# A change to a kernel

A Trainium2 kernel in raw Bass. Each change is traced through the code before it is run; then its result is given, and at the end why.

## The inputs

From the reference program:

~~~python
D_MODEL = 2048
BATCH = 1
SEQ = 256
DEPTH = 1
MEM_LEN = 256
A_HEADS = 6
A_HEAD_DIM = 128
A_KV_RANK = 256
IDX_HEADS = 16
IDX_DIM = 64
TOPK_MAX = 256
Q_BLOCK = 128
B_HEADS = 12
B_KV_HEADS = 2
B_HEAD_DIM = 64
WINDOW = 128
BAND_BLOCK = 128
C_HEADS = 4
C_HEAD_DIM = 128
NUM_BUCKETS = 32
MAX_DISTANCE = 128
EPS = 1e-6
A_WIDTH = A_HEADS * A_HEAD_DIM
B_WIDTH = B_HEADS * B_HEAD_DIM
B_KV_WIDTH = B_KV_HEADS * B_HEAD_DIM
C_WIDTH = C_HEADS * C_HEAD_DIM
N_BRANCH = 3
IN_SIZES = (A_WIDTH, A_KV_RANK, IDX_HEADS * IDX_DIM, IDX_DIM, IDX_HEADS, A_WIDTH,
            B_WIDTH, B_KV_WIDTH, B_KV_WIDTH, B_WIDTH,
            C_WIDTH, C_WIDTH,
            N_BRANCH * D_MODEL)
IN_COLS = sum(IN_SIZES)
N_META = 16
POOL_WIDTH = D_MODEL // 2
POOL_WINDOWS = (2, 4, 8, 16)
N_POOL_GROUPS = len(POOL_WINDOWS)
POOL_GROUP_DIM = POOL_WIDTH // N_POOL_GROUPS
CONV_WIDTH = D_MODEL // 2
CONV_KERNEL = 31
D_FF = 4 * D_MODEL
IN_COLS_2 = POOL_WIDTH + 2 * CONV_WIDTH + 2 * D_MODEL
def setup_inputs(seed=0):
    out = dict(first_inputs(seed))
    for name, value in second_inputs(seed + 1).items():
        if name != "x":
            out[name + "_2"] = value
    return out
def setup_inputs(seed=0):
    import zlib
    import numpy as np
    out = dict(_drawn_inputs(seed))
    spreads = {}
    factors = {'norm_g': 2.907,
     'kv_norm_g': 8.0,
     'idx_k_ln_g': 4.277,
     'idx_k_ln_b': 7.786,
     'q_norm_a': 8.0,
     'k_norm_a': 8.0,
     'q_norm_b': 8.0,
     'k_norm_b': 8.0,
     'sinks_b': 200.0,
     'mem_norm_g': 8.0,
     'q_norm_c': 8.0,
     'k_norm_c': 8.0,
     'gate_bias': 8.0,
     'b_dw_2': 200.0,
     'conv_ln_b_2': 200.0,
     'meta_2': 6.211,
     'g_pre_mix_2': 8.0,
     'pool_scale_2': 8.0,
     'conv_ln_g_2': 64.0,
     'g_post_mix_2': 8.0,
     'g_pre_mlp_2': 8.0,
     'g_post_mlp_2': 8.0}
    for name, (base, spread) in spreads.items():
        noise = np.random.default_rng([zlib.crc32(name.encode()), seed]).standard_normal(out[name].shape)
        drawn = base * np.exp(spread * noise) if base else spread * noise
        out[name] = __import__('jax').numpy.asarray(drawn.astype(out[name].dtype))
    for name, factor in factors.items():
        out[name] = (out[name] * factor).astype(out[name].dtype)
    return out
~~~

## The kernel

This version passes the check below. Parts that the changes do not touch are left out, as marked.

~~~python
import math
from contextlib import ExitStack
import numpy as np
import concourse.bass as bass
from concourse import mybir
F32 = mybir.dt.float32
F32R = mybir.dt.float32r
ALU = mybir.AluOpType
ACT = mybir.ActivationFunctionType
AX = mybir.AxisListType.X
P = 128
D = 2048
KT = D // P
T = 256
META = 16
# ... lines 16 to 30 left out
ROW = 512
SLAB = 4
STAGES = 8
COPIES = 16
PAIRS = 4
# ... lines 36 to 63 left out
class Chain:
    def __init__(self, eng, sem):
        self.eng, self.sem, self.n, self.term = eng, sem, 0, 0
    def __call__(self, ins):
        ins.then_inc(self.sem, 1)
        self.n += 1
        self.eng.wait_ge(self.sem, self.n + self.term)
    def put(self, ins):
        ins.then_inc(self.sem, 1)
        self.n += 1
def repeat(eng, count, unroll, body, chain=None, links=0):
# ... lines 75 to 94 left out
    def __init__(self, steps, parts, unroll, by_tile=0, in_turns=0):
        self.steps, self.parts, self.unroll, self.by_tile = steps, parts, unroll, by_tile
# ... lines 97 to 100 left out
        self.S = len(self.pieces)
    def place(self, slab0, group0):
        self.slab0, self.group0 = slab0, group0
# ... lines 104 to 111 left out
def build(nc, A, out):
    ctx = ExitStack()
    with ctx:
        ctx.enter_context(nc.sbuf_tensor("arena", [P, 53200], F32))
        BASE = 16512
        def at(name, kb, shape, dt=F32):
            return nc.alloc_sbuf_tensor_at(name, shape, dt, offset=BASE + int(kb * KB))
        def sem(name):
            return ctx.enter_context(nc.semaphore(name))
# ... lines 121 to 123 left out
        stage_rows = at("stage_rows", 0, [P, STAGES, 2, ROW])
        high_rows = at("high_rows", 32, [P, PAIRS, 2, ROW], F32R)
        low_rows = at("low_rows", 48, [P, PAIRS, 2, ROW], F32R)
# ... lines 127 to 136 left out
        Z = 85
# ... lines 138 to 176 left out
        x_rows = at("x_rows", Z + 106, [P, 2, D])
        meta_in = at("meta_in", Z + 68, [META, D])
        meta_t = at("meta_t", Z + 76, [P, KT, META])
# ... lines 180 to 196 left out
        mix_gain = at("mix_gain", Z + 32, [P, D])
        gain_rows = at("gain_rows", Z + 40, [P, D])
# ... lines 199 to 204 left out
        aux = ctx.enter_context(nc.psum_tensor("aux", [P, 4, 512], F32))
# ... lines 206 to 212 left out
        sinks = small[:, 56:68]
# ... lines 214 to 223 left out
        landed = [sem(f"landed{s}") for s in range(STAGES)]
        issued, high_done, split_done, used, acc_free = sem("issued"), sem("high_done"), sem("split_done"), sem("used"), sem("acc_free")
        act_link, dve_link, pool_link = sem("act_link"), sem("dve_link"), sem("pool_link")
        S = {}
        def s(name):
            if name not in S:
                S[name] = sem(name)
            return S[name]
        starts = bucket_starts()
        A = {n: (v[0] if v.shape[0] == 1 else v) for n, v in A.items()}
# ... lines 234 to 303 left out
        jobs = {}
# ... lines 305 to 313 left out
        for w, b, slabs, before in (("w_up_a", 0, 3, 0), ("w_up_c", 2, 2, 3), ("w_up_b", 1, 3, 5)):
# ... lines 315 to 329 left out
        for q in range(4):
# ... lines 331 to 335 left out
            order.append((f"w_down{q}", Job(4, [Part(A["w_down_2"], 0, [2] * 8, None, ("f_ready", 8 * q), cols=ROW, stride=ROW, row0=q * KT, rows=f_pair)], 2, LAST if q == 3 else 0)))
        slab0 = group0 = 0
        for name, job in order:
            slab0, group0 = job.place(slab0, group0)
# ... lines 340 to 351 stand in the diff
            sp.dma_start((stage_rows if p.by_rows else stage)[:, slot, 0:kt, 0:p.cols], src.rearrange("(k p) n -> p k n", p=P)).then_inc(landed[slot], 16)
        def round_high(act, job, i, u, idx):
            n, n_static = job.slab(i, u, idx)
            p, _, k, kt, _ = job.pieces[idx]
            slot, pr = n_static % STAGES, n_static % PAIRS
            act.wait_ge(landed[slot], 16 * (n_static // STAGES + 1) + i * (16 * (job.unroll * job.S // STAGES)))
            if job is jobs["w_up_first"] and idx < 3:
                act.activation(first_high[:, idx], stage_rows[:, slot], ACT.Copy).then_inc(high_done, 1)
                return
# ... lines 361 to 366 stand in the diff
            slot, pr = n_static % STAGES, n_static % PAIRS
# ... lines 368 to 373 stand in the diff
                              high[:, pr, 0:kt, 0:p.cols].bitcast(F32), ALU.subtract).then_inc(split_done, 1)
        def stream(eng, split, name, body=None, chain=None, links=0, beside=None, lead=None, hold=0, at_once=False):
            job = jobs[name]
            tail = -(-PAIRS // job.S)
            def step(i, u, known):
                for idx, (_, part, _, _, last) in enumerate(job.pieces):
                    ahead = u * job.S + idx + PAIRS
                    at = (i * job.unroll + u) * job.S + idx if lead or hold else 0
# ... lines 382 to 385 left out
                    if hold and at >= job.steps * job.S - hold:
                        pass
                    elif known:
                        n = job.slab0 + i * job.unroll * job.S + ahead
                        if n < len(stream_of_slabs):
                            j2, s2, idx2 = stream_of_slabs[n]
                            split(eng, j2, s2 // j2.unroll, s2 % j2.unroll, idx2)
                    else:
                        split(eng, job, i, ahead // job.S, ahead % job.S)
                    if last and body and not at_once:
                        body(i, u, part)
                    if beside:
                        beside((i * job.unroll + u) * job.S + idx)
            count = job.steps - tail
            looped = 0 if beside or count // job.unroll < 2 else count // job.unroll * job.unroll
# ... lines 401 to 404 left out
        def by_tile(pe, job, i, u, between):
            pieces = list(enumerate(job.pieces))[-job.by_tile:]
            for t in range(2):
                for idx, (p, part, k0, kt, _) in pieces:
                    n, n_static = job.slab(i, u, idx)
                    pr = n_static % PAIRS
                    _, bank, _ = job.group(i, u, part)
                    if t == 0:
# ... lines 413 to 415 left out
                        pe.wait_ge(split_done, STAGES + n + 1)
# ... lines 417 to 430 left out
        def first_by_tile(pe, job, between):
            g, bank, _ = job.group(0, 0, 0)
            pe.wait_ge(acc_free, g + 1)
            for t in range(2):
                for idx in range(4):
                    n, n_static = job.slab(0, 0, idx)
                    p, _, k0, kt, _ = job.pieces[idx]
                    if t == 0:
                        pe.wait_ge(split_done, STAGES + n + 1)
# ... lines 440 to 443 left out
                    high_src, low_src = (first_high[:, idx], first_low[:, idx]) if idx < 3 else (high_rows[:, n_static % PAIRS], low_rows[:, n_static % PAIRS])
# ... lines 445 to 452 left out
        def multiply(pe, job, i, u, beside=None, between=None, first_slab=None):
            for idx, (p, part, k0, kt, last) in enumerate(job.pieces):
                if job.by_tile and i * job.unroll + u == job.steps - 1 and idx >= job.S - job.by_tile:
                    if idx == job.S - job.by_tile:
                        by_tile(pe, job, i, u, between)
                    continue
                if job is jobs["w_up_first"] and idx < 4:
                    if idx == 0:
                        first_by_tile(pe, job, between)
                    continue
# ... lines 463 to 466 left out
                pr = n_static % PAIRS
                by_k = first_slab if idx < 2 else None
                if p.ready and not by_k:
                    name, before = p.ready
# ... lines 471 to 476 stand in the diff
                    first, final = k0 + k == 0, last and k == kt - 1
                    high, low = (v[:, pr, k, 0:p.cols] for v in ((high_rows, low_rows) if p.by_rows else (w_high, w_low)))
# ... lines 479 to 484 left out
                for j in range(0 if p.rows else p.cols // P):
                    bk = acc[:, 2 * bank + j, :]
                    def tile(w, k):
                        return w[:, pr, k, j * P:(j + 1) * P]
                    if p.width:
# ... lines 490 to 496 left out
                        continue
# ... lines 498 to 505 left out
                if beside:
                    beside((i * job.unroll + u) * job.S + idx)
        def group_done(eng, job, i, u, part=0):
            g, bank, last = job.group(i, u, part)
            eng.wait_ge(used, PAIRS + last + 1)
# ... lines 511 to 513 left out
        def fold(dve, dst, banks):
            return dve.tensor_reduce(dst, banks.rearrange("p j (h t) -> p j t h", h=2), AX, ALU.add)
        block = ctx.enter_context(nc.Block())
        @block.sync
        def _(sp):
# ... lines 519 to 525 stand in the diff
                if name == "mem_kv":
                    xr = x_of_rows
                    for n in range(job.S):
                        if n == 0:
                            sp.dma_start(mem_t[:, 0, :], A["mem_t"][:, 0, :]).then_inc(s("mem_in0"), 16)
                        if n < 2:
                            for k in range(2):
                                if (n, k) == (0, 1):
                                    sp.dma_start(mem_t[:, 1, :], A["mem_t"][:, 1, :]).then_inc(s("mem_in5"), 16)
                                sp.dma_start(stage_rows[:, n, k, :], A["w_mem_kv"][k * P:(k + 1) * P, n * ROW:(n + 1) * ROW]).then_inc(s(f"first_in{n}") if k == 0 else landed[n], 16)
                            sp.sem_inc(issued, 1)
                        else:
                            load_slab(sp, job, 0, 0, n)
                        for c, lo, hi in MEM_AFTER.get(n, ()):
                            sp.dma_start(mem_t[:, lo:hi, :], A["mem_t"][:, lo:hi, :]).then_inc(s(f"mem_in{c}"), 16)
                        if n in X_AFTER:
                            for c in X_AFTER[n]:
                                cols = slice(c * 512, (c + 1) * 512)
                                sp.dma_start(x_in[:, :, cols], xr[:, cols].rearrange("(t p) d -> p t d", p=P)).then_inc(s("x_in"), 16)
                        if n == 9:
# ... lines 546 to 551 stand in the diff
                t, r = e // 4, e % 4
                sp.wait_ge(s("rows_ready"), e + 1)
                sp.dma_start(out[0, t * P:(t + 1) * P, r * ROW:(r + 1) * ROW], y_rows[:, t, r * ROW:(r + 1) * ROW]).then_inc(s("stored"), 16)
            sp.wait_ge(s("stored"), 16 * 8)
        @block.gpsimd
        def _(pool):
# ... lines 558 to 576 left out
            for r in range(P // COPIES):
                first = r * COPIES
                pool.wait_ge(used, PAIRS + jobs["early"].slab0 + READ_AT + 2 * r)
# ... lines 580 to 588 left out
            for h in range(A_HEADS):
# ... lines 590 to 592 left out
                pool.tensor_tensor(mk[:, 0:P], toep[:, h, P:T], work[:, 0:P], ALU.add).then_inc(s("masked"), 1)
                pool.tensor_tensor(mk[:, P:3 * P], toep[:, h, :], work[:, P:3 * P], ALU.add).then_inc(s("masked"), 1)
# ... lines 595 to 603 left out
            def load_bias(n):
# ... lines 605 to 610 left out
                pool.dma_start(bias_ring[:, n % 2, :], A["gate_bias"][cols].partition_broadcast(P)).then_inc(s(f"bias_in{n % 2}"), 16)
# ... lines 612 to 615 left out
            for n in range(6):
                load_bias(n)
            gated(3, late[:, L_CQ:L_CQ + 4, :], L_CGATE, 4)
# ... lines 619 to 627 stand in the diff
            for g in range(4):
                pool.wait_ge(s("glu_sig"), g + 1)
                v = glu[:, 2 * g:2 * g + 2, TAPS - 1 - META:]
                pool.tensor_tensor(v, v, gate[:, g % 2, :].rearrange("p (a t) -> p a t", a=2), ALU.mult).then_inc(s("glu_done"), 1)
            for q, g in enumerate(POOL_ORDER):
# ... lines 633 to 637 left out
                for r in range(g + 1):
                    dst = window[:, r % 2, :].rearrange("p (a t) -> p a t", a=2)
                    link(pool.tensor_tensor(dst[:, :, 2 * reach - 1:TM], src[:, :, 2 * reach - 1:TM], src[:, :, reach - 1:TM - reach], ALU.add))
                    src = dst
# ... lines 642 to 650 stand in the diff
                pool.wait_ge(s("row_squared"), e + 1)
                pool.tensor_tensor(v, v, gain_rows[:, r * ROW:(r + 1) * ROW], ALU.mult).then_inc(s("y_scaled"), 1)
        @block.scalar
        def _(act):
# ... lines 655 to 666 left out
            def high_unit(pair, gain, q, first):
                act.wait_ge(s("turned_pe"), q + 1)
                for a in range(2):
                    k = 2 * q + a
                    act.activation(pair[:, k, 0, :], aux[:, q % 4, a * T:(a + 1) * T], ACT.Copy, scale=column(gain, k)).then_inc(s("pair_high"), 1)
            def high_mem(k):
                act.activation(mem_pair[:, k, 0, :], mem_t[:, k, :], ACT.Copy, scale=column("mem_norm_g", k)).then_inc(s("pair_high"), 1)
# ... lines 674 to 687 left out
            for n in range(2):
                act.wait_ge(s(f"first_in{n}"), 16)
                act.activation(high_rows[:, n, 0, :], stage_rows[:, n, 0, :], ACT.Copy).then_inc(s("first_high"), 1)
# ... lines 691 to 694 left out
                act.activation(high_rows[:, n, 1, :], stage_rows[:, n, 1, :], ACT.Copy).then_inc(high_done, 1)
# ... lines 696 to 698 left out
            def mem_evacuate(step, dst):
                banks, group = group_done(act, jobs["mem_kv"], 0, 0, step)
                act.wait_ge(acc_free, 2 + group)
                for t in range(2):
                    act.activation(dst[:, t, :], banks[:, t, :], ACT.Copy).then_inc(s("mem_rows"), 1)
                act.wait_ge(s("mem_rows"), 2 * step + 2)
# ... lines 705 to 708 left out
            def beside_mem(n):
# ... lines 710 to 712 left out
                if n == 7:
                    act.wait_ge(s("input_squared"), 1)
# ... lines 715 to 721 stand in the diff
                    for q in (2 * (n - 11), 2 * (n - 11) + 1):
                        high_unit(hT, "norm_g", q, 8)
# ... lines 724 to 734 left out
            def square_steps(name, n):
                i = stages(SQUARE_AT[name], n, 0)
                if i is None:
# ... lines 738 to 771 left out
            def head_steps(name, n):
                unit = stages(TURN_AT[name], n, 0)
                if unit is not None:
# ... lines 775 to 784 left out
                    act.activation(dst, turned_banks[:, 0:w], ACT.Copy).then_inc(s("probs_copied"), len(unit))
                for h in stages(LOGITS_AT[name], n, 1) or ():
# ... lines 787 to 798 left out
                    if kind == "B":
                        for t in range(2):
                            act.activation(esink[:, b, t:t + 1], sinks[:, c:c + 1], ACT.Exp, bias=negmax[:, b, t:t + 1]).then_inc(s("sink_exps"), 1)
            def turned_keys(dst, bank, gain, turned, count, done):
                act.wait_ge(s(turned), count)
                act.activation(dst, aux[:, bank, :].rearrange("p (a t) -> p a t", a=2), ACT.Copy, scale=gain).then_inc(s(done), 1)
            def beside_early(n):
# ... lines 806 to 819 left out
                if n == 17:
                    for a in range(2):
                        act.activation(ckv_pair[:, a, 0, :], early[:, E_CKV + a, :], ACT.Copy, scale=column("kv_norm_g", a)).then_inc(s("ckv_high"), 1)
# ... lines 823 to 825 left out
            def kv_body(i, u, part):
# ... lines 827 to 832 left out
                for t in range(2):
                    act.activation(kv_rows[:, t, r * ROW:(r + 1) * ROW], banks[:, t, :], ACT.Copy, scale=rs_col("ckv", t)).then_inc(s("kv_rows"), 1)
                act.wait_ge(s("kv_rows"), 2 * r + 2)
                act.sem_inc(acc_free, 1)
            def bkv_body(i, u, part):
                banks, group = group_done(act, jobs["bkv"], 0, 0)
                act.wait_ge(acc_free, 2 + group)
                for t in range(2):
                    act.activation(bkv[:, t, :], banks[:, t, 0:2 * P], ACT.Copy).then_inc(s("bkv_rows"), 1)
# ... lines 842 to 848 left out
            def beside_late(name):
                def steps(n):
# ... lines 851 to 868 left out
                    if n == 55:
                        act.wait_ge(s("bk_turned"), 1)
                        act.activation(kT_b[:], aux[:, 1, 0:T], ACT.Copy, scale=k_gain[:, 2:3]).then_inc(s("kb_ready"), 1)
# ... lines 872 to 883 left out
            def silu(name, first, steps, gates, rounds, n):
                r = {0: 0, 1: 1, 4: 2}.get(n, rounds)
                if r < rounds:
                    if r == 0:
                        act.wait_ge(s("gate_used"), steps)
                    silu_step(first + r, gates, r)
            def gate_groups(name, n0, split_before, beside):
                def body(i, u, part):
                    if part == 1:
                        return
                    r = i * jobs[name].unroll + u
# ... lines 895 to 903 left out
            def high_turned(pair, q, bank, turned_sem, done):
                act.wait_ge(s(turned_sem), q + 1)
                act.activation(pair[:, 2 * q:2 * q + 2, 0, :], aux[:, bank, :].rearrange("p (a t) -> p a t", a=2), ACT.Copy).then_inc(s(done), 1)
            def high_scaled(pair, q, bank, first_col, gain, turned_sem, done):
                act.wait_ge(s(turned_sem), q + 1)
                for a in range(2):
                    k = 2 * q + a
                    act.activation(pair[:, k, 0, first_col:first_col + T], aux[:, bank, a * T:(a + 1) * T], ACT.Copy,
                                   scale=column(gain, k)).then_inc(s(done), 1)
            def merged_high(name, n):
                r = MERGED_AT[name].get(n)
                if r is not None:
                    for q in (2 * r, 2 * r + 1):
                        high_turned(merged_pair, q, q % 2, "merged_turned", "merged_high")
            def beside_up_b(n):
# ... lines 919 to 925 stand in the diff
                            act.wait_ge(s("meta_squared"), r)
                        act.activation(rstd[0:META, 0:ROW], meta_in[:, r * ROW:(r + 1) * ROW], ACT.Square,
# ... lines 928 to 934 left out
            def residual_squares(n):
                r = SQUARES_AT.get(n)
                if r is None:
# ... lines 938 to 945 left out
            def residual_high(name, n):
                r = RESIDUAL_AT[name].get(n)
                if r is not None:
# ... lines 949 to 966 left out
            def d_high(name, n):
# ... lines 968 to 972 left out
                act.activation(d_pair[:, 2 * g:2 * g + 2, 0, :], tmp[:, q % 2, 0:2 * T].rearrange("p (a t) -> p a t", a=2), ACT.Copy).then_inc(s("d_high"), 1)
            rounding("glu_in", glu_body, beside_values)
            rounding("pools", beside=lambda n: d_high("pools", n))
            def layer_norm_steps(n):
# ... lines 977 to 986 left out
                if q is not None:
                    act.wait_ge(s("conv_scaled"), q + 1)
                    for k in (2 * q, 2 * q + 1):
                        act.activation(square[:, q % 2, (k % 2) * T:(k % 2 + 1) * T], conv[:, k, :], ACT.Sigmoid,
                                       bias=column("conv_ln_b_2", k), scale=column("conv_ln_g_2", k)).then_inc(s("conv_sig"), 1)
                        act.wait_ge(s("conv_sig"), k + 1)
                        act.activation(conv[:, k, :], conv[:, k, :], ACT.Identity,
                                       bias=column("conv_ln_b_2", k), scale=column("conv_ln_g_2", k)).then_inc(s("conv_affine"), 1)
            def conv_high(q):
# ... lines 996 to 998 left out
                act.activation(conv_pair[:, 2 * q:2 * q + 2, 0, :], conv[:, 2 * q:2 * q + 2, :], ACT.Copy).then_inc(s("conv_high"), 1)
            def sigmoid_rows(dst, banks, done, count):
                for t in range(2):
                    act.activation(dst[t], banks[:, t, :], ACT.Sigmoid, scale=rs_1[:, t:t + 1]).then_inc(s(done), 1)
                act.wait_ge(s(done), count)
                act.sem_inc(acc_free, 1)
            def gate_b_body(i, u, part):
                r = 4 * i + u
                banks, group = group_done(act, jobs["conv_gates"], i, u, part)
                if part == 1:
                    for a in range(2):
                        k = 2 * POOL_ORDER[r] + a
                        act.activation(y_pair[:, k, 0, :], banks[:, a, 0:T], ACT.Copy, scale=column("pool_scale_2", k)).then_inc(s("y_high"), 1)
# ... lines 1012 to 1045 left out
            def high_tile(q, t):
                for a in range(2):
                    k = 2 * q + a
                    act.activation(u2[:, k, 0, t * P:(t + 1) * P], aux[:, q, (2 * a + t) * P:(2 * a + t + 1) * P], ACT.Copy,
                                   scale=column("g_pre_mlp_2", k)).then_inc(s("u2_high"), 1)
# ... lines 1051 to 1112 left out
        def _(pe):
            def products(name, beside=None, between=None, first=None):
                job = jobs[name]
                if beside:
                    for step in range(job.steps):
                        multiply(pe, job, step // job.unroll, step % job.unroll, beside, between, None if step else first)
                    return
                repeat(pe, job.steps, job.unroll, lambda i, u: multiply(pe, job, i, u))
# ... lines 1121 to 1123 left out
            pe.sem_inc(used, PAIRS)
# ... lines 1125 to 1139 left out
            def first_products(n, k):
# ... lines 1141 to 1143 left out
                pe.wait_ge(split_done, STAGES + n + 1)
# ... lines 1145 to 1286 left out
            def beside_late(name):
                def steps(n):
# ... lines 1289 to 1402 left out
                    turn_tile(q, 0)
                    turn_tile(q, 1).then_inc(s("h2_turned"), 1)
            products("w_o_2", lambda n: mix_turn("w_o_2", n), turn_tile0)
# ... lines 1406 to 1412 stand in the diff
            dve.sem_inc(split_done, STAGES)
            dve.sem_inc(acc_free, 2)
            def bias_rows(eighth):
                dve.wait_ge(s("consts"), 3)
                for b in range(eighth * BUCKETS // 8, (eighth + 1) * BUCKETS // 8):
                    lo = T - starts[b + 1]
                    hi = T - starts[b]
                    mm = dve.tensor_scalar(brow[:, lo:hi], zrow[:, lo:hi], relT[:, b:b + 1], None, ALU.add)
# ... lines 1421 to 1423 left out
            def variance_of(r, src, inv_d, eps):
                dve.tensor_scalar(r, src, inv_d, eps, ALU.mult, ALU.add).then_inc(s("chain_var"), 1)
                dve.wait_ge(s("chain_root"), 8)
                link(dve.reciprocal(r, r))
            def chain_var(c, *parts):
                for kind, first, src, inv_d, eps in parts:
                    n = src.shape[-1]
                    link.put(dve.tensor_scalar(rs[:, RS[kind] + first:RS[kind] + first + n], src, inv_d, eps, ALU.mult, ALU.add))
# ... lines 1432 to 1460 left out
            def first_low_rows(n, k, done):
                dve.tensor_tensor(low_rows[:, n, k, :], stage_rows[:, n, k, :], high_rows[:, n, k, :].bitcast(F32), ALU.subtract).then_inc(done, 1)
# ... lines 1463 to 1469 left out
            first_low_rows(0, 1, split_done)
# ... lines 1471 to 1473 left out
            first_low_rows(1, 1, split_done)
# ... lines 1475 to 1479 left out
            def fold_into(name, dst, tile0=0, done=None):
                job = jobs[name]
                def body(i, u, part):
                    banks, group = group_done(dve, job, i, u)
                    g = i * job.unroll + u
# ... lines 1485 to 1490 left out
            def beside_mem(n):
                if n == 7:
                    dve.wait_ge(s("input_squared"), 2)
                    chain_var(0, ("x", 0, own("x", 2), 1.0 / D, EPS))
                    chain_inverse(0)
# ... lines 1496 to 1502 stand in the diff
                    for half in range(2):
                        dve.tensor_scalar(center[:, half * 64:half * 64 + 64], ident[0:64, 0:64], 1.0 / IDX_DIM, None, ALU.subtract).then_inc(s("center"), 1)
# ... lines 1505 to 1508 left out
            def ikw_body(i, u, part):
                banks, group = group_done(dve, jobs["ikw"], i, u)
                dve.wait_ge(acc_free, 2 + group)
                dve.tensor_reduce(ikw[:], banks[:, 0, :].rearrange("p (h t) -> p t h", h=2), AX, ALU.add).then_inc(acc_free, 1)
# ... lines 1513 to 1516 left out
            def index_steps(name, n):
# ... lines 1518 to 1520 left out
                for h in () if first is None else (first, first + 1):
# ... lines 1522 to 1524 left out
                    for t in range(2):
                        lo, hi = head_cols("A", t)
                        dve.scalar_tensor_tensor(out=score[:, lo:hi], in0=lg[:, h % 2, lo:hi], scalar=iw[:, t, h:h + 1], in1=score[:, lo:hi],
                                                 op0=ALU.mult, op1=ALU.add).then_inc(s("idx_added"), 1)
# ... lines 1529 to 1543 left out
            def head_logits(h):
# ... lines 1545 to 1547 left out
                products = aux[:, logits_bank(h), :]
# ... lines 1549 to 1553 left out
                for t in range(2):
                    lo, hi = head_cols(kind, t)
                    if kind == "A":
                        link.put(dve.scalar_tensor_tensor(out=l[:, lo:hi], in0=products[:, lo:hi], scalar=rs_col("aq", t * A_HEADS + c),
                                                          in1=bias_mask[b][:, lo:hi], op0=ALU.mult, op1=ALU.add))
                    elif kind == "B":
                        link.put(dve.scalar_tensor_tensor(out=l[:, lo:hi], in0=products[:, lo:hi], scalar=rs_col("bq", t * B_HEADS + c),
                                                          in1=toep[:, A_HEADS + c, T - (hi - lo):T], op0=ALU.mult, op1=ALU.add))
                if kind != "C":
                    dve.wait_ge(dve_link, link.n)
                for t in range(2):
                    lo, hi = head_cols(kind, t)
                    src = products[:, lo:hi] if kind == "C" else l[:, lo:hi]
                    link.put(dve.tensor_reduce(negmax[:, b, t:t + 1], src, AX, ALU.max))
# ... lines 1568 to 1574 stand in the diff
                    link(dve.scalar_tensor_tensor(out=negmax[:, b, :], in0=negmax[:, b, :], scalar=-1.0, in1=by_token, op0=ALU.mult, op1=ALU.mult))
                else:
                    link(dve.tensor_scalar(negmax[:, b, :], negmax[:, b, :], -1.0, None, ALU.mult))
# ... lines 1578 to 1581 left out
            def scale_probs(unit):
# ... lines 1583 to 1585 left out
                if HEADS[h0][0] == "B":
                    dve.wait_ge(s("sink_exps"), 2 * HEADS[last][1] + 2)
                    link(dve.tensor_tensor(denom[:, b0:b1, :], denom[:, b0:b1, :], esink[:, b0:b1, :], ALU.add))
# ... lines 1589 to 1616 left out
            def beside_early(n):
# ... lines 1618 to 1653 left out
                if n == 7:
                    dve.wait_ge(s("ik_products"), 3)
                    link(dve.scalar_tensor_tensor(out=ikn[:], in0=ikn[:], scalar=column("idx_k_ln_g"), in1=aux[:, 1, 0:T], op0=ALU.mult, op1=ALU.mult))
                    dve.tensor_scalar(ikn[:], ikn[:], column("idx_k_ln_b"), None, ALU.add).then_inc(s("ik_ready"), 1)
# ... lines 1658 to 1672 left out
            def beside_late(name):
                def steps(n):
# ... lines 1675 to 1724 left out
            def gated_product(name, n0, beside):
                job = jobs[name]
                def body(i, u, part):
# ... lines 1728 to 1731 left out
                    if part == 0:
# ... lines 1733 to 1735 left out
                        for t in range(2):
                            dve.tensor_tensor(tmp[:, t, 0:ROW], banks[:, t, :], bias_ring[:, n % 2, :], ALU.add).then_inc(s("gate_in"), 1)
# ... lines 1738 to 1752 left out
                    for t in range(2):
                        dve.tensor_tensor(merged[:, t, cols], merged[:, t, cols], gate[:, t, 0:ROW], ALU.add).then_inc(s("gate_used"), 1)
# ... lines 1755 to 1759 left out
            def merged_low(name, n):
                r = MERGED_AT[name].get(n - 1)
                if r is not None:
                    for q in (2 * r, 2 * r + 1):
                        low_turned(merged_pair, q, q % 2, "merged_high", "merged_ready")
            def beside_up_b(n):
                r = {3: 0, 4: 1, 6: 2}.get(n)
                if r is not None:
# ... lines 1768 to 1774 left out
            def wo_body(i, u, part):
                banks, _ = group_done(dve, jobs["w_o"], i, u)
# ... lines 1777 to 1783 stand in the diff
                dve.sem_inc(acc_free, 1)
            def residual_low(name, n):
                r = RESIDUAL_AT[name].get(n if name == "glu_in" else n - 1)
                if r is not None:
                    for q in (2 * r, 2 * r + 1):
                        low_scaled(uT, q, 2 + q % 2, META, "g_pre_mix_2", "u_high", 0)
# ... lines 1790 to 1796 stand in the diff
                    v = tmp[:, 0, 0:KT * META].rearrange("p (k t) -> p k t", k=KT)
                    link(dve.tensor_tensor(v, meta_t[:],
                                           params[:, g0:g0 + KT].unsqueeze(2).to_broadcast([P, KT, META]), ALU.mult))
# ... lines 1800 to 1802 left out
                if n == 31:
                    dve.wait_ge(s("h1_squared"), 8)
                    link(dve.tensor_reduce(rs_1, sums_1, AX, ALU.add))
                    dve.tensor_scalar(rs_1, rs_1, 1.0 / D, EPS, ALU.mult, ALU.add).then_inc(s("chain_var"), 1)
# ... lines 1807 to 1957 left out
            def conv_out_body(i, u, part):
# ... lines 1959 to 1966 left out
                for t in range(2):
                    dve.tensor_tensor(m[:, t, cols], m[:, t, cols], gate_b[:, t, cols], ALU.add).then_inc(s("m_rows"), 1)
            def mix_low(name, n):
                r = MIXED_AT[name].get(n - 1)
                if r is not None:
# ... lines 1972 to 1976 left out
            def gained(banks, r, t):
                cols = slice(r * ROW, (r + 1) * ROW)
                link.put(dve.tensor_tensor(mixed[:, t, cols], banks[:, t, :], mix_gain[:, cols], ALU.mult))
            def mixed_body(i, u, part):
                r = 2 * i + u
                if r == 3:
# ... lines 1983 to 1989 stand in the diff
                dve.wait_ge(dve_link, link.n)
                dve.sem_inc(acc_free, 1)
            _, last_bank, _ = jobs["w_o_2"].group(1, 1, 0)
            last_banks = acc[:, 2 * last_bank:2 * last_bank + 2, :]
            def add_mixed(r, t):
                v = h_rows[:, t, r * ROW:(r + 1) * ROW]
                dve.scalar_tensor_tensor(out=v, in0=mixed[:, t, r * ROW:(r + 1) * ROW], scalar=rs_2[:, t:t + 1], in1=v,
                                         op0=ALU.mult, op1=ALU.add).then_inc(s("h2_rows"), 1)
# ... lines 1998 to 2005 left out
            def last_mixed(n):
# ... lines 2007 to 2009 left out
                t = {28: 0, 31: 1}.get(n)
                if t is not None:
                    if t == 0:
# ... lines 2013 to 2015 left out
                        link(dve.tensor_reduce(rest_2, sums_2[:, :, 0:3], AX, ALU.add))
                        link(dve.tensor_scalar(rest_2, rest_2, 1.0 / D, EPS, ALU.mult, ALU.add))
                    dve.wait_ge(s("mix_squared"), 7 + t)
                    dve.tensor_scalar(rs_2[:, t:t + 1], sums_2[:, t, 3:4], 1.0 / D, rest_2[:, t:t + 1], ALU.mult, ALU.add).then_inc(s("chain_var"), 1)
# ... lines 2020 to 2054 left out
            def up_body(name, first=0):
                job = jobs[name]
                def body(i, u, part):
                    banks, _ = group_done(dve, job, i, u, part)
                    g = first + i * job.unroll + u + part
# ... lines 2060 to 2069 left out
            def down_body(q):
                job = jobs[f"w_down{q}"]
                def body(i, u, part):
                    r = i * job.unroll + u
# ... lines 2074 to 2077 left out
                    for t in range(2):
# ... lines 2079 to 2081 left out
                        else:
                            dve.tensor_tensor(v, banks[:, t, :], v, ALU.add).then_inc(s("down"), 1)
                    dve.wait_ge(s("down"), 8 * q + 2 * r + 2)
# ... lines 2085 to 2091 stand in the diff
                _, bank, _ = jobs["w_down3"].group(1, 1, 0)
                cols = slice(3 * ROW, 4 * ROW)
                for t in range(2):
# ... lines 2095 to 2099 left out
                    dve.tensor_tensor(v, acc[:, 2 * bank + t, :], v, ALU.add).then_inc(s("down"), 1)
                    dve.wait_ge(s("down"), 24 + 7 + t)
                    link.put(dve.tensor_tensor(tmp[:, t, 0:ROW], v, gain_rows[:, cols], ALU.mult))
                    dve.wait_ge(s("row_squared"), 7 + t)
                    dve.tensor_scalar(out_rs[:, t:t + 1], row_sums[:, t, 3:4], 1.0 / D, out_rest[:, t:t + 1], ALU.mult, ALU.add).then_inc(s("chain_var"), 1)
                    dve.wait_ge(s("chain_root"), 11 + t)
                    link(dve.reciprocal(out_rs[:, t:t + 1], out_rs[:, t:t + 1]))
                    for r in range(4):
# ... lines 2108 to 2110 left out
                        dve.scalar_tensor_tensor(out=v, in0=v if r < 3 else tmp[:, t, 0:ROW], scalar=out_rs[:, t:t + 1],
                                                 in1=h_rows[:, t, r * ROW:(r + 1) * ROW], op0=ALU.mult, op1=ALU.add).then_inc(s("rows_ready"), 1)
            splitting("w_up_first", first_body, beside=beside_first, at_once=True)
            for q in range(4):
                splitting(f"w_up{q}", up_body(f"w_up{q}", 0 if q else 2), 3, beside=None if q else beside_up0)
                splitting(f"w_down{q}", down_body(q))
                if q == 0:
                    dve.wait_ge(s("h2_squared"), 8)
                    link(dve.tensor_reduce(eps_3, sums_3, AX, ALU.add))
# ... lines 2120 to 2148 left out
~~~

## The check

Each version is built for the chip and then run in the instruction-level simulator with its race detector on. The run must end, and the outputs must be finite and agree with the reference within bounds. A version can fail by a data race, a semaphore race, a deadlock, NaN or inf, wrong values, a read of memory that it has not written, or a refusal by the build. The simulator fills memory that was never written with NaN and refuses most reads of bytes that still belong to an earlier tile.

## Change 1, to the kernel above

~~~diff
--- before.py
+++ after.py
@@ -340,12 +340,24 @@
             jobs[name] = job
         names = [name for name, _ in order]
         stream_of_slabs = [(job, step, idx) for _, job in order for step in range(job.steps) for idx in range(job.S)]
+        ADDED = {}
+        for q in range(3):
+            job = jobs[f"w_down{q}"]
+            for step in range(job.steps - 1):
+                for idx in range(1, job.S, 2):
+                    ADDED[job.slab0 + step * job.S + idx] = len(ADDED)
+        low_added = [sem(f"low_added{b}") for b in range(2)]
+        def wait_added(eng, n):
+            e = ADDED.get(n) if isinstance(n, int) else None
+            if e is not None:
+                eng.wait_ge(low_added[e % 2], 16 * (e // 2 + 1))
         def load_slab(sp, job, i, u, idx):
             step = i * job.unroll + u
             n, n_static = job.slab(i, u, idx)
             p, _, k, kt, _ = job.pieces[idx]
             slot = n_static % STAGES
             sp.wait_ge(split_done, n + 1)
+            wait_added(sp, n - STAGES if isinstance(n, int) else None)
             sp.sem_inc(issued, 1)
             rows = slice((p.row0 + k) * P, (p.row0 + k + kt) * P)
             src = p.w[rows, bass.ds(p.col0 + step * p.stride, p.cols)] if p.stride else p.w[POOL_ORDER[step], :, :]
@@ -361,6 +373,8 @@
             act.wait_ge(used, n + 1)
             src, high = (stage_rows, high_rows) if p.by_rows else (stage, w_high)
             act.activation(high[:, pr, 0:kt, 0:p.cols], src[:, slot, 0:kt, 0:p.cols], ACT.Copy).then_inc(high_done, 1)
+            if isinstance(n, int) and n in ADDED:
+                act.activation(low_rows[:, pr], stage_rows[:, slot], ACT.Copy, scale=-1.0).then_inc(s("low_negated"), 1)
         def subtract_low(dve, job, i, u, idx):
             n, n_static = job.slab(i, u, idx)
             p, _, k, kt, _ = job.pieces[idx]
@@ -368,6 +382,10 @@
             dve.wait_ge(high_done, n + 1)
             if job is jobs["w_up_first"] and idx < 3:
                 dve.tensor_tensor(first_low[:, idx], stage_rows[:, slot], first_high[:, idx].bitcast(F32), ALU.subtract).then_inc(split_done, 1)
+                return
+            if isinstance(n, int) and n in ADDED:
+                dve.wait_ge(split_done, STAGES + n)
+                dve.sem_inc(split_done, 1)
                 return
             src, high, low = (stage_rows, high_rows, low_rows) if p.by_rows else (stage, w_high, w_low)
             dve.tensor_tensor(low[:, pr, 0:kt, 0:p.cols], src[:, slot, 0:kt, 0:p.cols],
@@ -471,6 +489,7 @@
                     pe.wait_ge(s(name), before + ((0 if p.stride else 2 * u) + k0 + kt + 1) // 2)
                 if not by_k:
                     pe.wait_ge(split_done, STAGES + n + 1)
+                    wait_added(pe, n)
                 for k in range(kt if p.rows else 0):
                     if by_k:
                         by_k(idx, k)
@@ -519,7 +538,7 @@
             def other_params():
                 sp.dma_start(params[:, N0:PARAMS], A["params"][:, N0:PARAMS]).then_inc(s("params_in"), 16)
                 sp.dma_start(relT[:], A["rel_bias_t"]).then_inc(s("params_in"), 16)
-                sp.dma_start(sinks, A["sinks_b"].partition_broadcast(P)).then_inc(s("sinks_in"), 16)
+                sp.dma_start(sinks, A["sinks_b"].partition_broadcast(P)).then_inc(s("params_in"), 16)
             x_of_rows = A["x"][0] if A["x"].shape[0] == 1 else A["x"]
             for name in names:
                 job = jobs[name]
@@ -546,6 +565,11 @@
                             other_params()
                     sp.wait_ge(s("pair_ready"), 8)
                     sp.dma_start(mem_in[:], A["mem"].rearrange("(t p) d -> p t d", p=P)).then_inc(s("mem_rows_in"), 16)
+                    continue
+                if name in ("w_down0", "w_down1", "w_down2"):
+                    for step in range(job.steps):
+                        for idx in range(job.S):
+                            load_slab(sp, job, step // job.unroll, step % job.unroll, idx)
                     continue
                 repeat(sp, job.steps, job.unroll, lambda i, u: [load_slab(sp, job, i, u, idx) for idx in range(job.S)])
             for e in range(8):
@@ -619,9 +643,9 @@
             for n in range(6, 10):
                 load_bias(n)
             pool.wait_ge(s("pv_copied"), len(HEADS))
-            pool.dma_start(meta_in[:], A["meta_2"]).then_inc(s("meta_in"), 16)
-            pool.dma_start(meta_t[:], A["meta_t"]).then_inc(s("meta_in"), 16)
-            pool.dma_start(x_rows[:], (A["x"][0] if A["x"].shape[0] == 1 else A["x"]).rearrange("(t p) d -> p t d", p=P)).then_inc(s("x_back"), 16)
+            pool.dma_start(meta_in[:], A["meta_2"]).then_inc(s("rows_back"), 16)
+            pool.dma_start(meta_t[:], A["meta_t"]).then_inc(s("rows_back"), 16)
+            pool.dma_start(x_rows[:], (A["x"][0] if A["x"].shape[0] == 1 else A["x"]).rearrange("(t p) d -> p t d", p=P)).then_inc(s("rows_back"), 16)
             gated(5, late[:, L_BQ:L_BQ + 6, :], L_BGATE, 6)
             for n in (10, 11):
                 load_bias(n)
@@ -642,9 +666,12 @@
                     reach *= 2
                 pool.sem_inc(s("windowed"), 1)
             pool.wait_ge(used, PAIRS + jobs["conv_out"].slab0)
-            pool.dma_start(mix_gain[:], A["g_post_mix_2"].partition_broadcast(P)).then_inc(s("mix_gain_in"), 16)
-            pool.dma_start(gain_rows[:], A["g_post_mlp_2"].partition_broadcast(P)).then_inc(s("gain_in"), 16)
-            pool.wait_ge(s("gain_in"), 16)
+            pool.dma_start(mix_gain[:], A["g_post_mix_2"].partition_broadcast(P)).then_inc(s("gains_in"), 16)
+            pool.dma_start(gain_rows[:], A["g_post_mlp_2"].partition_broadcast(P)).then_inc(s("gains_in"), 16)
+            pool.wait_ge(s("gains_in"), 32)
+            for n, e in ADDED.items():
+                pool.wait_ge(s("low_negated"), e + 1)
+                pool.dma_start(low_rows[:, n % PAIRS], stage_rows[:, n % STAGES].bitcast(F32R), accum_op=ALU.add).then_inc(low_added[e % 2], 16)
             for e in range(6):
                 r, t = e // 2, e % 2
                 v = y_rows[:, t, r * ROW:(r + 1) * ROW]
@@ -715,7 +742,7 @@
                     row_squares(x_in, "x", 1, "input_squared")
                     chain_root(0)
                 if n == 10:
-                    act.wait_ge(s("params_in"), 32)
+                    act.wait_ge(s("params_in"), 48)
                 if n == 14:
                     mem_evacuate(0, mk_rows)
                 if 11 <= n < 15:
@@ -919,7 +946,7 @@
                 silu("w_up_b", 5, 16, L_BGATE, 3, n)
                 merged_high("w_up_b", n)
                 if n == 34:
-                    act.wait_ge(s("meta_in"), 32)
+                    act.wait_ge(s("rows_back"), 48)
                     act.wait_ge(s("sums_set"), 1)
                     for r in range(4):
                         if r >= 1:
@@ -1406,7 +1433,7 @@
             products("w_up_first", lambda n: turn_h2(3) if n == 4 else None, turn_rest)
             for q in range(4):
                 products(f"w_up{q}", turn_f if q == 0 else None)
-                products(f"w_down{q}", (lambda n: None) if q == 3 else None)
+                products(f"w_down{q}", lambda n: None)
         @block.vector
         def _(dve):
             link = Chain(dve, dve_link)
@@ -1496,7 +1523,7 @@
                     for t in range(2):
                         dve.tensor_scalar(x_in[:, t, :], x_in[:, t, :], rs_col("x", t), None, ALU.mult).then_inc(s("x_scaled"), 1)
                 if n == 9:
-                    dve.wait_ge(s("params_in"), 32)
+                    dve.wait_ge(s("params_in"), 48)
                     for i, (a, b) in enumerate((("q_norm_a", "k_norm_a"), ("q_norm_c", "k_norm_c"), ("q_norm_b", "k_norm_b"))):
                         link(dve.tensor_tensor(k_gain[:, i:i + 1], column(a), column(b), ALU.mult))
                 if n == 12:
@@ -1568,7 +1595,7 @@
                 dve.wait_ge(dve_link, link.n)
                 if kind == "B":
                     if c == 0:
-                        dve.wait_ge(s("sinks_in"), 16)
+                        dve.wait_ge(s("params_in"), 48)
                     link(dve.tensor_scalar(negmax[:, b, :], negmax[:, b, :], sinks[:, c:c + 1], -1.0, ALU.max, ALU.mult))
                 elif kind == "C":
                     by_token = rs[:, RS["cq"] + c:RS["cq"] + c + C_HEADS + 1:C_HEADS]
@@ -1777,7 +1804,7 @@
                 r = 2 * i + u
                 cols = slice(r * ROW, (r + 1) * ROW)
                 if r == 0:
-                    dve.wait_ge(s("x_back"), 16)
+                    dve.wait_ge(s("rows_back"), 48)
                 for t in range(2):
                     dve.tensor_tensor(h_rows[:, t, cols], banks[:, t, :], x_rows[:, t, cols], ALU.add).then_inc(s("h1_rows"), 1)
                 dve.wait_ge(s("h1_rows"), 2 * r + 2)
@@ -1790,7 +1817,7 @@
             def beside_wo(n):
                 merged_low("w_o", n)
                 if n == META_AT + 1:
-                    dve.wait_ge(s("meta_in"), 32)
+                    dve.wait_ge(s("rows_back"), 48)
                     dve.wait_ge(s("merged_ready"), 8)
                     dve.wait_ge(s("meta_squared"), 4)
                     g0 = COL["g_pre_mix_2"]
@@ -1983,7 +2010,7 @@
                     return
                 banks, _ = group_done(dve, jobs["w_o_2"], i, u)
                 if r == 0:
-                    dve.wait_ge(s("mix_gain_in"), 16)
+                    dve.wait_ge(s("gains_in"), 32)
                 for t in range(2):
                     dve.wait_ge(s("mix_squared"), 2 * r + t + 1)
                     gained(banks, r, t)
@@ -2085,7 +2112,7 @@
                     dve.sem_inc(acc_free, 1)
                 return body
             def last_down():
-                dve.wait_ge(s("gain_in"), 16)
+                dve.wait_ge(s("gains_in"), 32)
                 dve.wait_ge(s("row_squared"), 6)
                 link(dve.tensor_reduce(out_rest, row_sums[:, :, 0:3], AX, ALU.add))
                 link(dve.scalar_tensor_tensor(out=out_rest, in0=out_rest, scalar=1.0 / D, in1=eps_3, op0=ALU.mult, op1=ALU.add))
~~~

### Trace

1. The diff, in order:
- A map `ADDED` (odd `idx`, steps 0 to 2 of `w_down0..2`), semaphores `low_added[0..1]`, helper `wait_added`; `load_slab` gains a wait.
- `round_high` gains a second ACT write, into `low_rows`, counted by `low_negated`.
- `subtract_low` skips its subtract for `ADDED` and only counts `split_done`.
- `multiply` gains `wait_added(pe, n)`.
- `sinks_in` joins `params_in`, waits 32 become 48.
- SP unrolls `w_down0..2`.
- `meta_in` and `x_back` join `rows_back` (48).
- `mix_gain_in` and `gain_in` join `gains_in` (32); Pool adds the accumulating DMAs.
- PE unrolls all `w_down` jobs.

2. Numbers. Each `w_down` has `[2] * 8`, so S = 8, with steps = 4 and unroll = 2. With slab0 = B, the odd slabs are B+1, 3, 5, 7, then B+9 to B+15, then B+17 to B+23: 12 per job, 36 in all. For `w_down0`, e = 0 is B+1, e = 1 is B+3, e = 11 is B+23. Jobs are placed in order, so the dictionary runs in rising n, as Pool and ACT both need.

3. Value. The old low is `stage - high`. The new form is `activation(low_rows[:, pr], stage_rows[:, slot], ACT.Copy, scale=-1.0)`, which gives the negated value rounded to F32R, then `accum_op=ALU.add` of the stage. Does the negated rounding equal -high? `high` comes from the same engine, input and output dtype, and only the sign differs; rounding to nearest is symmetric. The sum is stage - high, the same small residual. Shapes are [P, 2, 512] on both sides, matching kt = 2 and cols = 512. The value holds.

4. Legality. The Trainium skill's DMA page gives accumulation and casting to the GpSimd queue only, and treats a float32r destination as a cast. This DMA is on `pool`, SBUF to SBUF, 4 KiB contiguous per partition, with 128 partitions outermost. The source is bitcast so both sides carry one dtype. ACT writing F32R SBUF is already done for `high_rows`. The skill does not say whether the builder objects to accumulation in F32R; this stays a residual risk.

5. Does every engine see n as an integer where `ADDED` matters? SP: direct Python loops. PE: `lambda n: None` is truthy, so `products` takes the unrolled branch. ACT and DVE: tail = ceil(4/8) = 1, count = 3, and 3 // 2 = 1 < 2 gives `looped` = 0, so the steps are known. Slabs B to B+3 are split from the tail of the preceding `w_up`, through `stream_of_slabs[n]`, with integers too. All four agree on each odd slab.

6. Can ACT overwrite `low_rows[:, pr]` while PE reads it? For B+5, pr is that of B+1. ACT first passes `act.wait_ge(used, n + 1)`; `used` starts at PAIRS, so PE has finished B+1. For B+1 the earlier owner is a `w_up` slab under the same count. For step 3, DVE writes B+25 after `high_done`, itself behind `used`. Ordered.

7. Accumulation against its neighbours. Pool waits `low_negated >= e + 1`, attached to the ACT write itself, before DMA e reads and writes the slot. PE waits `split_done` and then `low_added`. The skill warns that nothing holds the bytes between the accumulate's read and write; the next writer of that slot is behind PE, which is behind full completion. No other access falls between.

8. Two DMAs in flight on one semaphore? The skill warns that a later DMA's partial increments can fill an earlier threshold. DMA e+2 on `low_added[e % 2]` belongs to slab n+4 or later. Its negate needs PE done with n, and PE waited `16 * (e // 2 + 1)` first. For e = 0: wait 16; e = 2 (B+5) is issued only afterwards, taking it to 32. For e = 12, first of `w_down1`, threshold 112, e = 10 gave 96 and was consumed. For e = 35: 16 * 18 = 288, with 18 DMAs on that semaphore. The threshold cannot be met early.

9. Stage reuse. Slab n+8 overwrites the source. For B+9, `load_slab` waits `split_done >= B+10`, then `wait_added` for B+1, i.e. 16. This covers the DMA read and, through `low_negated`, ACT's second read. The last added slab B+23 is replaced by B+31, step 3 of the same job. Does the following `w_up`, whose load may be looped with no such wait, reuse an added slab? Its first eight loads replace B+24 to B+31, none of them in `ADDED`.

10. `split_done`. For an added slab DVE waits `high_done >= n + 1` and `split_done >= STAGES + n`, then `sem_inc`. The own wait matters because a sequencer increment does not wait for engine completion; here slab n-1's attached increment has landed first. The later even subtract is counted after it. At B+1 the value is STAGES+B+1 and becomes STAGES+B+2, as PE requires.

11. Deadlock? Pool reaches the new loop after `gains_in` 32, both DMAs issued just above. DMA e needs ACT on n, ACT needs PE on n-4, PE needs only DMAs before e. SP for n+8 needs DMA e, whose data landed long before. Pool's later `row_squared` work serves `w_down3`; the printed `last_down` needs it only there, and the added DMAs finish without it. No cycle.

12. Merged semaphores. `params_in` has three printed DMAs, 16 each, issued together without waits between; all printed waits are 48. `rows_back` has three and waits 48; `gains_in` two and waits 32. Every threshold is the full sum, so mixed completions cannot meet it early. ACT at n = 34 now also needs `x_rows`, issued right after `meta_t`: nothing blocks it. Any wait on an old name in lines left out cannot be checked.

13. Semaphore count: plus `low_added0`, `low_added1`, `low_negated`; minus `sinks_in`, one of the two for rows, one of the two for gains. The net change is zero. No SBUF is added.

14. Weighing. No failure follows from the printed lines. The riskiest access is the accumulating DMA that reads a stage slot and rewrites `low_rows`; `wait_added` in PE and SP closes it, with `used` preventing overlap on each semaphore. What remains is the builder's acceptance of F32R accumulation and unseen waits. The forecast is a pass.

Verdict before the run: it passes the check (chance of passing: 80 in 100).

### Result

The version passed the check. It also gave the right result on a Trainium2 chip.

## Why change 1 passed

A near version failed with a semaphore race:

~~~text
SemaphoreRace: SP (I-1892) waits for semaphore $110 split_done >= 492, which can be met by DVE (I-19388) (incremented it to 492) and also by DVE (I-19390) (incremented it to 493): on hardware the wait may pass after either.
~~~

From that version to this one:

~~~diff
--- before.py
+++ after.py
@@ -385,4 +385,5 @@
                 return
             if isinstance(n, int) and n in ADDED:
+                dve.wait_ge(split_done, STAGES + n)
                 dve.sem_inc(split_done, 1)
                 return
~~~

The easiest place to break is the branch in `subtract_low` that replaces a DVE subtract by `dve.sem_inc(split_done, 1)`. For an added slab n, the increment just before it is normally attached to slab n-1's `tensor_tensor`. That one fires when the engine completes. `sem_inc` is a sequencer operation, and the Trainium skill (PSUM page) says the sequencer waits only for earlier instructions to be dispatched, not to complete.

The near version lacked `dve.wait_ge(split_done, STAGES + n)`. Its message says SP's wait for 492, by its form the `sp.wait_ge(split_done, n + 1)` in `load_slab`, could be met by either of two DVE increments. Likely I-19388 is the subtract of slab 483 and I-19390 the bare increment for 484, since STAGES is 8; the message does not name the slabs. If the bare one lands first, 492 no longer proves that slab 483's subtract has finished reading its stage slot, which SP then reloads.

With the wait, the count must already hold slab n-1's increment, so the order is fixed. The rule comes from the message and that page. The near version on a chip: not run.

The accumulating DMA is ordered too: `low_negated` comes before it, and `wait_added` holds both PE's read and SP's reuse of the slot.

The trace in hindsight. The forecast was right. Step 10 decided it: it names the own wait and the reason, that a sequencer increment does not wait for engine completion. Steps 7 to 9 close the accumulate and the reuse of its source slot; the thresholds 112, 96 and 288 recount correctly. Step 4's doubt about the builder and F32R accumulation is settled: it was built, and the chip gave the right result. Step 12's doubt about unseen waits on old names did not come true. Step 3 assumed symmetric rounding, which no printed line states; the results agree with it. Step 11 rested partly on left-out lines for the `row_squared` work.

To carry over. When an engine instruction carrying a counted increment is replaced by a bare `sem_inc` on the same semaphore, check that a wait from which the earlier instruction's completion follows (such as one on the preceding count) or an explicit drain stands before it, or that it is ordered after every wait that the preceding count is meant to meet, because the sequencer can increment before the earlier instruction completes.
